# A change to a kernel

A Trainium2 kernel in Tile. Each change is traced through the code before it is run; then its result is given, and at the end why.

## The inputs

From the reference program:

~~~python
D_MODEL = 1024
BATCH = 1
SEQ = 512
DEPTH = 1
A_HEADS = 4
A_HEAD_DIM = 128
IDX_HEADS = 8
IDX_DIM = 64
TOPK_MAX = 256
B_HEADS = 4
B_KEY_DIM = 128
B_VAL_DIM = 128
B_CHUNK = 64
C_HEADS = 4
C_Q_RANK = 384
C_KV_RANK = 256
C_NOPE = 128
C_ROPE = 64
C_V = 128
ROPE_THETA = 10000.0
REL_BUCKETS = 32
REL_MAX_DIST = 128
D_FF = -(-8 * D_MODEL // (3 * 256)) * 256
QBLOCK = 128
EPS = 1e-6
N_BRANCH = 3
NEG_BIG = -1e30
LB_FLOOR = 1e-30
A_WIDTH = A_HEADS * A_HEAD_DIM
B_WIDTH = B_HEADS * B_VAL_DIM
C_WIDTH = C_HEADS * C_V
IN_SPLITS = (A_HEADS * A_HEAD_DIM, A_HEAD_DIM, A_HEAD_DIM,
             IDX_HEADS * IDX_DIM, IDX_DIM, IDX_HEADS,
             B_HEADS * B_KEY_DIM, B_HEADS * B_KEY_DIM,
             B_HEADS * B_VAL_DIM, B_HEADS * B_VAL_DIM,
             C_Q_RANK, C_KV_RANK, C_ROPE,
             N_BRANCH * D_MODEL)
IN_COLS = sum(IN_SPLITS)
kernel_name = 'hybrid_dsa_hgrn2_mla_block'
_drawn_inputs = setup_inputs
def setup_inputs(seed: int = 0) -> dict:
    key = jax.random.key(seed)
    ks = jax.random.split(key, 24)
    f32 = jnp.float32
    res_scale = (2 * DEPTH) ** -0.5
    def dense(k, shape, fan_in, scale=1.0):
        return jax.random.normal(k, shape, f32) * (scale * fan_in ** -0.5)
    def gain(k, shape):
        return 1.0 + 0.02 * jax.random.normal(k, shape, f32)
    x = jax.random.normal(ks[0], (BATCH, SEQ, D_MODEL), f32)
    offset = jax.random.randint(ks[1], (BATCH, 1), 0, 4096, dtype=jnp.int32)
    positions = offset + jnp.arange(SEQ, dtype=jnp.int32)[None, :]
    return {
        'x': x,
        'positions': positions,
        'w_in': dense(ks[2], (DEPTH, D_MODEL, IN_COLS), D_MODEL),
        'w_up_a': dense(ks[3], (DEPTH, A_WIDTH, D_MODEL), A_WIDTH),
        'w_up_b': dense(ks[4], (DEPTH, B_WIDTH, D_MODEL), B_WIDTH),
        'w_up_c': dense(ks[5], (DEPTH, C_WIDTH, D_MODEL), C_WIDTH),
        'w_out': dense(ks[6], (DEPTH, D_MODEL, D_MODEL), D_MODEL, res_scale),
        'mla_q_norm': gain(ks[7], (DEPTH, C_Q_RANK)),
        'mla_w_qb': dense(ks[8], (DEPTH, C_Q_RANK, C_HEADS * (C_NOPE + C_ROPE)), C_Q_RANK),
        'mla_kv_norm': gain(ks[9], (DEPTH, C_KV_RANK)),
        'mla_w_kvb': dense(ks[10], (DEPTH, C_KV_RANK, C_HEADS * (C_NOPE + C_V)), C_KV_RANK),
        'hgrn_lb_logits': 0.5 * jax.random.normal(ks[11], (DEPTH, B_HEADS * B_KEY_DIM), f32),
        'hgrn_out_norm': gain(ks[12], (DEPTH, B_VAL_DIM)),
        'rel_bias': 0.5 * jax.random.normal(ks[13], (REL_BUCKETS, A_HEADS), f32),
        'attn_norm': gain(ks[14], (DEPTH, D_MODEL)),
        'ffn_norm': gain(ks[15], (DEPTH, D_MODEL)),
        'w_ffn_gate': dense(ks[16], (DEPTH, D_MODEL, D_FF), D_MODEL),
        'w_ffn_up': dense(ks[17], (DEPTH, D_MODEL, D_FF), D_MODEL),
        'w_ffn_down': dense(ks[18], (DEPTH, D_FF, D_MODEL), D_FF, res_scale),
        'final_norm': gain(ks[19], (D_MODEL,)),
    }
def setup_inputs(seed=0):
    import zlib
    import numpy as np
    out = dict(_drawn_inputs(seed))
    spreads = {}
    factors = {'mla_q_norm': 8.0,
     'mla_kv_norm': 8.0,
     'hgrn_out_norm': 8.0,
     'attn_norm': 4.17,
     'ffn_norm': 5.267,
     'final_norm': 8.049,
     'rel_bias': 2.987}
    for name, (base, spread) in spreads.items():
        noise = np.random.default_rng([zlib.crc32(name.encode()), seed]).standard_normal(out[name].shape)
        drawn = base * np.exp(spread * noise) if base else spread * noise
        out[name] = __import__('jax').numpy.asarray(drawn.astype(out[name].dtype))
    for name, factor in factors.items():
        out[name] = (out[name] * factor).astype(out[name].dtype)
    return out
~~~

## The kernel

This version passes the check below. Parts that the changes do not touch are left out, as marked.

~~~python
from contextlib import ExitStack
import numpy as np
import concourse.bass as bass
import concourse.tile as tile
from concourse import mybir
from concourse._compat import with_exitstack
F32 = mybir.dt.float32
F32R = mybir.dt.float32r
I32 = mybir.dt.int32
I8 = mybir.dt.int8
BF16 = mybir.dt.bfloat16
AF = mybir.ActivationFunctionType
ALU = mybir.AluOpType
PSUM = bass.MemoryType.PSUM
T = 512
NT = 4
D = 1024
NF = 22
NG = 37
WARM = 11
PLAIN = (0, 1, 2, 13)
SLACK = 500.0
EPS = 1e-6
NEG = -1e30
GONE = -3e38
INV_FREQ = ['0x1.0000000000000p+0', '0x1.7ff2220000000p-1', '0x1.1feb340000000p-1', '0x1.afd1360000000p-2',
# ... lines 27 to 30 left out
            '0x1.9e7c6e0000000p-9', '0x1.36d21a0000000p-9', '0x1.d22a500000000p-10', '0x1.5d931c0000000p-10',
            '0x1.0624de0000000p-10', '0x1.8929180000000p-11', '0x1.26d42c0000000p-11', '0x1.ba2e4c0000000p-12',
            '0x1.4b96be0000000p-12', '0x1.f150280000000p-13', '0x1.74eea60000000p-13', '0x1.17a8e40000000p-13']
TWO_PI = (6.28125, 0.0019378662109375, -2.559031372584286e-06)
INV_TWO_PI = 0.15915494309189535
ROUND = 12582912.0
LOG_STEP = 7.694373607635498
LOG_SCALE = 0.0625 * float(np.exp(-0.504 / LOG_STEP))
PI_F = 3.1415925
C_AQ, C_AK, C_AV, C_IQ, C_IK, C_BQ, C_BF, C_BI, C_BG, C_CQ, C_CKV, C_KPE, C_G = (
    0, 512, 640, 768, 1280, 1352, 1864, 2376, 2888, 3400, 3784, 4040, 4104)
def _consts():
    f = np.zeros((128, 512 + 32), np.float32)
    p = np.arange(128)
    f[:, 384:512] = np.where(p[None, :] <= p[:, None], 0.0, NEG)
    f[:, 512:544] = np.array([float.fromhex(v) for v in INV_FREQ], np.float32)[None, :]
    lv = np.zeros((128, 5, 16), np.int32)
    q = np.arange(32)
    for n in range(5):
        h = 1 << n
        s, t = p[:, None] % 32, q[q % (2 * h) >= h][None, :]
        lv[:, n] = (s // (2 * h) == t // (2 * h)) & (s % (2 * h) < h)
    return f, lv.reshape(128, 80)
class Buf:
    def __init__(self, plan, cls, shape, dt, name):
        self.cls, self.shape, self.dt = cls, tuple(shape), dt
        self.slot, self.real, self.left, self.free_at, self.log = None, None, 0, 0.0, []
        plan.count += 1
        self.name = f"{name}_{plan.count}"
class View:
    def __init__(self, buf, idx, steps=()):
        self.buf, self.idx, self.steps = buf, idx, steps
    @property
    def shape(self):
        return (128,) + self.idx.shape
    def __getitem__(self, key):
        key = key if isinstance(key, tuple) else (key,)
        return View(self.buf, self.idx[key[1:]], self.steps + (lambda a: a[key],))
    def rearrange(self, pattern, **sizes):
        left, right = (p.strip() for p in pattern.split("->"))
        def groups(side):
            out, depth = [], None
            for w in side.replace("(", " ( ").replace(")", " ) ").split()[1:]:
                if w == "(":
                    depth = []
                elif w == ")":
                    out.append(depth)
                    depth = None
                elif depth is not None:
                    depth.append(w)
                else:
                    out.append([w])
            return out
        known = dict(sizes)
        for grp, n in zip(groups(left), self.idx.shape):
            for w in grp:
                if w in known:
                    n //= known[w]
            for w in grp:
                known.setdefault(w, n)
        atoms = [w for grp in groups(left) for w in grp]
        order = [atoms.index(w) for grp in groups(right) for w in grp]
        idx = self.idx.reshape([known[w] for w in atoms]).transpose(order)
        idx = idx.reshape([int(np.prod([known[w] for w in grp])) for grp in groups(right)])
        return View(self.buf, idx, self.steps + (lambda a: a.rearrange(pattern, **sizes),))
    def part(self, a, b):
        return View(self.buf, self.idx, self.steps + (lambda v: v[a:b],))
    def bitcast(self, dt):
        return View(self.buf, self.idx, self.steps + (lambda a: a.bitcast(dt),))
    def to_broadcast(self, shape):
        return View(self.buf, np.broadcast_to(self.idx, shape[1:]), self.steps + (lambda a: a.to_broadcast(shape),))
    def real(self):
        b = self.buf
        if b.real is None:
            pool, tag = b.slot
            b.real = pool.tile([128, *b.shape], b.dt, tag=tag, name=b.name)
        a = b.real
        for s in self.steps:
            a = s(a)
        return a
class Op:
    __slots__ = ("choices", "prio", "deps", "users", "ready", "bufs", "start", "end", "engine", "late")
TABLES = (AF.Exp, AF.Ln, AF.Sigmoid, AF.Silu, AF.Sin)
class Plan:
    LIMIT = {"sw": 18, "sf": 5, "fs": 8, "mm": 4, "up": 2, "ot": 2, "s": 3, "t": 3, "wh": 2, "wl": 2, "whx": 1, "wlx": 1,
             "sm": 5, "pT": 5, "mux": 5, "dist": 1, "bucket": 1, "bits": 1, "ah": 5, "al": 5}
    def __init__(self, slots):
        self.slots, self.ops, self.shift, self.count, self.gate = slots, [], 0, 0, None
    def tile(self, cls, shape, dt=F32, name="", tag=None):
        b = Buf(self, cls, shape, dt, name)
        b.tag = tag or cls
        return View(b, np.arange(int(np.prod(shape))).reshape(shape))
    def engine(self, name):
        plan = self
        class E:
            def __getattr__(self, method):
                return lambda *a, **k: plan.add([(name, method, a, k)])
        return E()
    def add(self, choices):
        op = Op()
        op.choices, op.prio = choices, self.shift + len(self.ops)
        op.deps, op.users, op.ready, op.bufs, op.late = set(), [], 0.0, [], 0
        _, method, a, k = choices[0]
        args = list(a) + list(k.values())
        outs = [k[n] for n in ("out", "accum_out") if n in k]
        if "out" not in k:
            outs.append(a[0])
        for v in args:
            if not isinstance(v, View):
                continue
            write = any(v is o for o in outs)
            b = v.buf
            mask = 0
            for i in np.unique(v.idx // 64) if b.cls != "bank" else (0,):
                mask |= 1 << int(i)
            keep = []
            for other, m, w in b.log:
                if m & mask and (write or w) and other is not op:
                    op.deps.add(other)
                if not (write and m | mask == mask):
                    keep.append((other, m, w))
            keep.append((op, mask, write))
            b.log = keep
            if b not in op.bufs:
                op.bufs.append(b)
                b.left += 1
        if self.gate:
            op.deps.add(self.gate)
        for d in op.deps:
            d.users.append(op)
        op.late = len(op.deps)
        self.ops.append(op)
        return op
    @staticmethod
    def cost(engine, method, a, k):
# ... lines 166 to 171 left out
        if engine == "PE":
            rhs = a[2]
            n = rhs.idx.size
            if method == "transpose":
                return 109.0
            if rhs.buf.dt == F32R:
                return n / 2.4 + 3 if n >= 256 else n * 4 / 2.4
            return n * 4 / 2.4
        if engine == "ACT":
            return n / 1.2 + (52 if psum else 93) + 93 * sum(isinstance(k.get(x), View) for x in ("scale", "bias")) + (92 if "accum_out" in k else 0)
        if engine == "DVE":
            if method == "reciprocal":
                return n * 8 / 0.96 + 68
            one = method in ("tensor_copy", "tensor_scalar") and not psum
            return n / (1.92 if one else 0.96) + 68 + (60 if method == "scalar_tensor_tensor" else 0)
        if method == "tensor_tensor" and k.get("op") == ALU.pow:
            return 165.0 * n + 300
        if method == "tensor_scalar":
            return n * 2.5 + 176 if k["op0"] in (ALU.is_le, ALU.is_equal, ALU.is_ge) else n * 0.832 + 162
        return n * 2.105 + 147
    def run(self):
        LAT = {"PE": 190.0, "SP": 0.0}
        engines = ("PE", "DVE", "ACT", "Pool", "SP")
        clock = {e: 0.0 for e in engines}
        avail = {e: [] for e in engines}
        dma, table = 0.0, None
        for op in self.ops:
            if not op.late:
                for c in op.choices:
                    avail[c[0]].append(op)
        order = []
        free = {c: [(0.0, s) for s in v] for c, v in self.slots.items()}
        held = {}
        left = len(self.ops)
        queue = sorted((o for o in self.ops if o.choices[0][0] == "SP"), key=lambda o: o.prio)
        def room(op):
            t = 0.0
            for b in op.bufs:
                if b.slot is None:
                    if not free[b.cls] or held.get(b.tag, 0) >= self.LIMIT.get(b.tag, 99):
                        return None
                    t = max(t, min(f for f, _ in free[b.cls]))
            return t
        while left:
            best = None
            for e in engines:
                tf = clock[e]
                opts = []
                for op in avail[e] if e != "SP" else queue[0:1]:
                    if op.late:
                        continue
                    r = room(op)
                    if r is not None:
                        opts.append((max(tf, op.ready, r), op.prio, op))
                if not opts:
                    continue
                o = min(opts, key=lambda o: o[:2])
                if best is None or o[0] < best[0]:
                    best = (o[0], e, o[2])
# ... lines 231 to 241 left out
            if e == "ACT" and len(c[2]) > 2 and c[2][2] in TABLES and c[2][2] != table:
                table = c[2][2]
                dur += 1280.0
            if e == "SP":
                queue.pop(0)
                clock[e] = start + 460.0
                dma = max(dma, start + 1100.0) + dur
                end = dma + 910.0
            else:
# ... lines 251 to 253 left out
                avail[x[0]].remove(op)
            for b in op.bufs:
                if b.slot is None:
                    i = min(range(len(free[b.cls])), key=lambda i: free[b.cls][i][0])
                    b.slot = free[b.cls].pop(i)[1]
                    held[b.tag] = held.get(b.tag, 0) + 1
                b.left -= 1
                b.free_at = max(b.free_at, end + LAT.get(e, 130.0))
                if not b.left:
                    free[b.cls].append((b.free_at, b.slot))
                    held[b.tag] -= 1
            for u in op.users:
                same = any(x[0] == e for x in u.choices)
                u.ready = max(u.ready, end + (0.0 if same and e == "PE" else LAT.get(e, 130.0)) + (
                    SLACK if not same and u.choices[0][0] == "PE" else 0.0))
                u.late -= 1
                if not u.late:
                    for x in u.choices:
                        avail[x[0]].append(u)
            order.append((op, c))
            left -= 1
        return order
    def emit(self, nc):
        real = {"PE": nc.tensor, "DVE": nc.vector, "ACT": nc.scalar, "Pool": nc.gpsimd, "SP": nc.sync}
        fix = lambda v: v.real() if isinstance(v, View) else v
        for op, (e, method, a, k) in self.run():
            getattr(real[e], method)(*[fix(v) for v in a], **{n: fix(v) for n, v in k.items()})
@with_exitstack
def block_kernel(ctx: ExitStack, tc: tile.TileContext, x, positions, w_in, w_up_a, w_up_b, w_up_c, w_out, mla_q_norm,
                 mla_w_qb, mla_kv_norm, mla_w_kvb, hgrn_lb_logits, hgrn_out_norm, rel_bias, attn_norm, ffn_norm,
                 w_ffn_gate, w_ffn_up, w_ffn_down, final_norm, consts_f, consts_i, out):
    nc = tc.nc
    slots = {}
    for cls, n in (("st", 24), ("raw", 3), ("big", 10), ("hT", 2), ("g", NG), ("bank", 8)):
        pool = ctx.enter_context(tc.tile_pool(name="p_" + cls, bufs=1, **(dict(space=PSUM) if cls == "bank" else {})))
        slots[cls] = [(pool, f"{cls}{i}") for i in range(n)]
    cpool = ctx.enter_context(tc.tile_pool(name="cpool", bufs=1))
    plan = Plan(slots)
    V, A, P, PE, SP = (plan.engine(e) for e in ("DVE", "ACT", "Pool", "PE", "SP"))
    names = [0]
    def nm(s):
        names[0] += 1
        return f"{s}{names[0]}"
    def g(shape=(128, 512), dt=F32, name="g"):
        return plan.tile("g", shape[1:], dt, name)
    def o8(dt=F32R, name="o8"):
        return plan.tile("big", (4, 512), dt, name, tag="o8")
    def st(n=1, name="st"):
        return plan.tile("st", (n,), F32, name)
    def const(shape, dt=F32, name="c"):
        v = plan.tile(nm("const"), shape, dt, name)
        slots[v.buf.cls] = [(cpool, v.buf.cls)]
        v.buf.left = 1
        return v
    def bank(tag, shape=(128, 512)):
        return plan.tile("bank", shape[1:], F32, "ps", tag=tag)
    f32 = lambda ap: ap.bitcast(F32)
    def bcast(ap_1d, n):
        return bass.AP(tensor=ap_1d.tensor, offset=ap_1d.offset, ap=[[0, 128], [1, n]])
    xt = []
    def load_x(t):
        xa = g(name="xa")
        xb = g(name="xb")
        SP.dma_start(xa, x[0, t * 128:(t + 1) * 128, 0:512])
        SP.dma_start(xb, x[0, t * 128:(t + 1) * 128, 512:1024])
        xt.append((xa, xb))
    ident = const((128,), F32, "ident")
    P.memset(ident, 0.0)
    P.affine_select(out=ident, in_=ident, compare_op=ALU.not_equal, fill=1.0, base=0, pattern=[[-1, 128]],
                    channel_multiplier=1)
    warm = bank("t")
    for _ in range(WARM):
        PE.matmul(warm[:, 0:128], ident, ident, start=True, stop=True)
    mhalf = const((8,), F32, "mhalf")
    P.memset(mhalf, -0.5)
    load_x(0)
    gn = (g(name="gna"), g(name="gnb"))
    for i in range(2):
        SP.dma_start(gn[i], bcast(attn_norm[0, i * 512:(i + 1) * 512], 512))
    class W:
        pass
    def unit(segs, kt, width, tag=""):
        w = W()
        w.kt = kt
        w.hi = plan.tile("big", (kt, width), F32R, "whi", tag="wh" + tag)
        w.lo = plan.tile("big", (kt, width), F32R, "wlo", tag="wl" + tag)
        kk = max(1, min(kt, 1024 // width))
        while kt % kk:
            kk -= 1
        for k0 in range(0, kt, kk):
            n = min(kk, kt - k0)
            raw = plan.tile("raw", (n, width), F32, "raw")
            for src, c0 in segs:
                cols = src.shape[-1] if len(src.shape) == 2 else src.shape[-1] * src.shape[-2]
                s = src[k0 * 128:(k0 + n) * 128]
                if len(src.shape) == 2:
                    SP.dma_start(raw[:, :, c0:c0 + cols], s.rearrange("(k p) c -> p k c", p=128))
                else:
                    for k in range(n):
                        SP.dma_start(
                            raw[:, k, c0:c0 + cols].rearrange("p (a b) -> p a b", b=src.shape[-1]),
                            s[k * 128:(k + 1) * 128])
            A.copy(w.hi[:, k0:k0 + n], raw)
            V.tensor_sub(w.lo[:, k0:k0 + n], raw, f32(w.hi[:, k0:k0 + n]))
        return w
    def mm3(o, lh, ll, rh, rl, first, last):
        PE.matmul(o, lh, rh, start=first, stop=False)
        PE.matmul(o, lh, rl, start=False, stop=False)
        PE.matmul(o, ll, rh, start=False, stop=last)
    def colsA(o, w, c0, h, kt, tt=slice(0, 512)):
        for k in range(kt):
            mm3(o[:, tt], w.hi[:, k, c0:c0 + 128], w.lo[:, k, c0:c0 + 128], h[0][:, k, tt], h[1][:, k, tt], k == 0,
                k == kt - 1)
    def rowsB(o, h, t, w, c0, n, kt, k0=0, first=True, last=True):
        tt = slice(t * 128, (t + 1) * 128)
        for k in range(kt):
            mm3(o, h[0][:, k0 + k, tt], h[1][:, k0 + k, tt], w.hi[:, k, c0:c0 + n], w.lo[:, k, c0:c0 + n],
                first and k == 0, last and k == kt - 1)
    def rstd(m, n, name="r"):
        r = st(n, name)
        P.tensor_tensor(r, m, mhalf[:, 0:n], op=ALU.pow)
        return r
    def rms2(ss, name):
        m = st(1, "ms")
        V.scalar_tensor_tensor(m, ss[:, 0:1], EPS, ss[:, 1:2], op0=ALU.add, op1=ALU.add)
        return rstd(m, 1, name)
    def rms(ss, n, name):
        m = st(n, "ms")
        V.tensor_scalar(m, ss, EPS, None, op0=ALU.add)
        return rstd(m, n, name)
    def split_ps(hi_ap, lo_ap, pst):
        A.copy(hi_ap, pst)
        V.tensor_sub(lo_ap, pst, f32(hi_ap))
    hT = (plan.tile("hT", (8, 512), F32R, "hT_hi"), plan.tile("hT", (8, 512), F32R, "hT_lo"))
# ... lines 388 to 405 left out
    def src(c0, n):
        return wi[:, c0:c0 + n]
# ... lines 408 to 414 left out
    def rows_group(segs, width, put):
        pst = [bank("mm") for _ in range(NT)]
        nk = min(8, 2048 // width)
        while 8 % nk:
            nk -= 1
        for k0 in range(0, 8, nk):
            w = unit([(s[k0 * 128:(k0 + nk) * 128], c) for s, c in segs], nk, width)
            for t in range(NT):
                rowsB(pst[t][:, :width], hT, t, w, 0, width, nk, k0=k0, first=k0 == 0, last=k0 + nk == 8)
        for t in range(NT):
            put(t, pst[t])
    ikh = g(dt=F32R, name="ikh")
    ikl = (g(dt=F32R, name="ike"), g(dt=F32R, name="iko"))
    def two_parts(hi, los, pt, tt):
        A.copy(hi[:, tt], pt)
        for e, lo in enumerate(los):
            a, b = (0, 64) if e == 0 else (64, 128)
            V.tensor_sub(lo[:, tt].part(a, b), pt.part(a, b), f32(hi[:, tt]).part(a, b))
    def zeros(los):
        for e, lo in enumerate(los):
            for c in range(0, 512, 256):
                A.copy(lo[:, c:c + 256].part(*((64, 128), (0, 64))[e]), cm[:, 0:256].part(*((64, 128), (0, 64))[e]))
    def put1(t, p):
        A.copy(va[:, t], p[:, 0:128])
        ikz = g((128, 2, 64), name="ikz")
        for e in range(2):
            A.copy(ikz[:, e], p[:, 128:192])
        A.copy(iw[:, t], p[:, 192:200])
        A.copy(kpn[:, t], p[:, 200:264])
        pt = bank("t", (128, 128))
        PE.transpose(pt, ikz.rearrange("p a b -> p (a b)"), ident)
        two_parts(ikh, ikl, pt, slice(t * 128, (t + 1) * 128))
    def put4(t, p):
        cq[t] = g((128, 384), name="cq")
        A.copy(cq[t], p[:, 0:384])
    def put3(t, p):
        ckk[t] = g((128, 256), name="ckk")
        A.copy(ckk[t], p[:, 0:256])
    cqp = [bank("mm") for _ in range(NT)]
    wcq = []
    def cq_half(e):
        wcq.append(unit([(src(C_CQ, 384)[512 * e:512 * e + 512], 0)], 4, 384))
    def cq_mm(t, e):
        rowsB(cqp[t][:, :384], hT, t, wcq[e], 0, 384, 4, k0=4 * e, first=e == 0, last=e == 1)
# ... lines 459 to 481 left out
    SP.dma_start(invf, consts_f[:, 512:544])
    ci = const((5, 16), I8, "ci")
    cw = g((128, 5, 16), I32, "cw")
    SP.dma_start(cw.rearrange("p a b -> p (a b)"), consts_i)
    A.copy(ci, cw)
    id32 = const((1, 32), F32, "id32")
    for i in range(4):
        A.copy(id32[:, 0].part(32 * i, 32 * i + 32), ident[:, 32 * i:32 * i + 32].part(32 * i, 32 * i + 32))
    pos_i = const((4,), I32, "pos_i")
    SP.dma_start(pos_i, positions[0].rearrange("(a p) -> p a", p=128))
    posr_i = g(dt=I32, name="posr_i")
    SP.dma_start(posr_i, bass.AP(tensor=positions.tensor, offset=positions.offset, ap=[[0, 128], [1, 512]]))
    rb = const((32, 4), F32, "rb")
    SP.dma_start(rb.rearrange("p b h -> p (b h)"),
                 bass.AP(tensor=rel_bias.tensor, offset=rel_bias.offset, ap=[[0, 128], [1, 128]]))
    lbl = const((4,), F32, "lbl")
    SP.dma_start(lbl, hgrn_lb_logits[0].rearrange("(a p) -> p a", p=128))
    hgn = const((1,), F32, "hgn")
    SP.dma_start(hgn, hgrn_out_norm[0].rearrange("(p a) -> p a", a=1))
    qng = g((128, 384), name="qng")
    SP.dma_start(qng, bcast(mla_q_norm[0], 384))
    kvg = g((128, 256), name="kvg")
    SP.dma_start(kvg, bcast(mla_kv_norm[0], 256))
    zeros(ikl)
    rows_group([(src(C_AV, 128), 0), (src(C_IK, 72), 128), (src(C_KPE, 64), 200)], 264, put1)
    pos_f = const((4,), F32, "pos_f")
    V.tensor_copy(pos_f, pos_i)
    posr = g(name="posr")
    V.tensor_copy(posr, posr_i)
    sncs = g((128, 2, 4, 32), name="sncs")
    sn, cs = sncs[:, 0], sncs[:, 1]
    ang = g((128, 4, 32), name="ang")
    for t in range(NT):
        V.tensor_scalar(ang[:, t], invf, pos_f[:, t:t + 1], None, op0=ALU.mult)
    kk_ = g((128, 4, 32), name="kk")
    V.tensor_scalar(kk_, ang, INV_TWO_PI, ROUND, op0=ALU.mult, op1=ALU.add)
    V.tensor_scalar(kk_, kk_, ROUND, None, op0=ALU.subtract)
    for c in TWO_PI:
        V.scalar_tensor_tensor(ang, kk_, -c, ang, op0=ALU.mult, op1=ALU.add)
    V.tensor_scalar(ang, ang, PI_F, -PI_F, op0=ALU.min, op1=ALU.max)
    A.activation(sn, ang, AF.Sin)
    A.activation(cs, ang, AF.Sin, scale=0.5)
    V.tensor_mul(cs, cs, cs)
    V.tensor_scalar(cs, cs, -2.0, 1.0, op0=ALU.mult, op1=ALU.add)
    lbe = const((4,), F32, "lbe")
    V.tensor_sub(lbe, lbl, lbl)
    A.activation(lbe, lbe, AF.Exp)
    lbr = const((4,), F32, "lbr")
    V.reciprocal(lbr, lbe)
    V.tensor_mul(lbe, lbe, lbr)
    lb = const((4,), F32, "lb")
    V.tensor_sub(lb, lbe, lbe)
    lbm = const((4,), F32, "lbm")
    V.tensor_scalar(lbm, lb, 1e-30, None, op0=ALU.max)
    om = const((4,), F32, "om")
    V.tensor_scalar(om, lb, -1.0, 1.0, op0=ALU.mult, op1=ALU.add)
    rbd = const((16, 4), F32, "rbd")
    rb2 = rb.rearrange("p (k two) h -> p k two h", two=2)
    V.tensor_sub(rbd, rb2[:, :, 1], rb2[:, :, 0])
    cqT = (o8(name="cqT_hi"), o8(name="cqT_lo"))
    ckT = (o8(name="ckT_hi"), o8(name="ckT_lo"))
    kph = g(dt=F32R, name="kph")
    kpl = (g(dt=F32R, name="kpe"), g(dt=F32R, name="kpo"))
    zeros(kpl)
    def rope(dst, a, heads, t):
        c = cs[:, t:t + 1].to_broadcast([128, heads, 32]) if heads > 1 else cs[:, t:t + 1]
        s = sn[:, t:t + 1].to_broadcast([128, heads, 32]) if heads > 1 else sn[:, t:t + 1]
        tmp = g((128, heads, 64), name="rt")
        V.tensor_mul(dst[:, :, 0:32], a[:, :, 0:32], c)
        V.tensor_mul(tmp[:, :, 0:32], a[:, :, 32:64], s)
        V.tensor_mul(dst[:, :, 32:64], a[:, :, 32:64], c)
        V.tensor_mul(tmp[:, :, 32:64], a[:, :, 0:32], s)
        V.tensor_sub(dst[:, :, 0:32], dst[:, :, 0:32], tmp[:, :, 0:32])
        V.tensor_add(dst[:, :, 32:64], dst[:, :, 32:64], tmp[:, :, 32:64])
# ... lines 556 to 593 left out
    IDX_SCALE = float(np.float32((64 ** -0.5) * (8 ** -0.5)))
    for i in range(1, NT):
        S = 128 * (i + 1)
        sc = g(name="score")
        score[i] = sc
        for h in range(8):
            p = bank("s")
            q = iqT[h][:, i * 128:(i + 1) * 128]
            PE.matmul(p[:, :S], q, ikh[:, :S], start=True, stop=False)
            PE.matmul(p[:, :S], q, ikl[h % 2][:, :S], start=False, stop=True)
            rl = g(name="rl")
            A.activation(rl[:, :S], p[:, :S], AF.Relu)
            if h == 0:
                V.tensor_scalar(sc[:, :S], rl[:, :S], iw[:, i, 0:1], None, op0=ALU.mult)
            else:
                V.scalar_tensor_tensor(sc[:, :S], rl[:, :S], iw[:, i, h:h + 1], sc[:, :S], op0=ALU.mult, op1=ALU.add)
        V.scalar_tensor_tensor(sc[:, :S], sc[:, :S], IDX_SCALE, cm[:, 512 - S:512], op0=ALU.mult, op1=ALU.add)
    def topk_round(i):
        S = 128 * (i + 1)
        m8 = st(8, "m8")
        V.max(m8, score[i][:, :S])
        V.match_replace(score[i][:, :S], m8, score[i][:, :S], GONE)
    bias = {}
    def bias_unit(parts, heads):
        n = sum(128 * (i + 1) for i, _ in parts)
        d = plan.tile("g", (512,), F32, "dist", tag="dist")[:, :n]
        for i, c in parts:
            V.tensor_scalar(d[:, c:c + 128 * (i + 1)], posr[:, 0:128 * (i + 1)], -1.0, pos_f[:, i:i + 1], op0=ALU.mult,
                            op1=ALU.add)
        b = plan.tile("g", (512,), F32, "bucket", tag="bucket")[:, :n]
        V.tensor_scalar(b, d, 16.0, LOG_SCALE, op0=ALU.max, op1=ALU.mult)
        A.activation(b, b, AF.Ln)
        V.tensor_scalar(b, b, LOG_STEP, ROUND, op0=ALU.mult, op1=ALU.add)
        V.tensor_scalar(b, b, ROUND, 0.0, op0=ALU.subtract, op1=ALU.max)
        V.tensor_scalar(d, d, 0.0, 16.0, op0=ALU.max, op1=ALU.min)
        V.scalar_tensor_tensor(b, b, 15.0, d, op0=ALU.min, op1=ALU.add)
        bits = plan.tile("g", (4, 512), I8, "bits", tag="bits")
        for k in (4, 3, 2, 1):
            V.tensor_scalar(bits[:, k - 1, :n], b, float(1 << k), None, op0=ALU.is_ge)
            V.scalar_tensor_tensor(b, bits[:, k - 1, :n], -float(1 << k), b, op0=ALU.mult, op1=ALU.add)
        per = 512 // n
        for h0 in range(0, 4, per):
            stack = []
            for k in range(16):
                leaf = plan.tile("g", (per, n), F32, "mux", tag="mux" if k else "g")
                for e in range(per):
                    dk, tk = rbd[:, k, h0 + e:h0 + e + 1], rb[:, 2 * k, h0 + e:h0 + e + 1]
                    plan.add([("ACT", "activation", (leaf[:, e], b, AF.Identity), dict(scale=dk, bias=tk)),
                              ("DVE", "tensor_scalar", (leaf[:, e], b, dk, tk), dict(op0=ALU.mult, op1=ALU.add))])
                stack.append(leaf)
                lev = 0
                while k >> lev & 1:
                    top = stack.pop()
                    m = bits[:, lev:lev + 1, :n]
                    V.copy_predicated(stack[-1], m.to_broadcast([128, per, n]) if per > 1 else m, top)
                    lev += 1
            for e in range(per):
                for i, c in parts:
                    bias[h0 + e, i] = stack[0][:, e, c:c + 128 * (i + 1)]
    def block_mask(i):
        S = 128 * (i + 1)
        if i == 0:
            n = cm[:, 384:512]
        else:
            n = g(name="neg")[:, :S]
            V.tensor_scalar(n, score[i][:, :S], -2e38, NEG, op0=ALU.is_gt, op1=ALU.mult)
        for h in range(4):
            V.tensor_add(bias[h, i], bias[h, i], n)
    plan.shift += 1000000
    for i in range(1, NT):
        for _ in range(16):
            topk_round(i)
    plan.shift -= 1000000
    def background(fn, *a):
        plan.shift += 1000000
        plan.gate = plan.ops[-1]
        fn(*a)
        plan.gate = None
        plan.shift -= 1000000
    background(bias_unit, [(3, 0)], range(4))
    SC_C = float(np.float32(192 ** -0.5))
    wq = mla_w_qb[0].rearrange("k (h c) -> k h c", c=192)
    wk = mla_w_kvb[0].rearrange("k (h c) -> k h c", c=256)
    w = unit([(wq[:, :, 0:128], 0)], 3, 512)
    qnT = []
    for h in range(4):
        p = bank("mm")
        colsA(p, w, 128 * h, cqT, 3)
        q = g(name="qnT")
        A.activation(q, p, AF.Copy, scale=SC_C)
        qnT.append(q)
    w = unit([(wk[:, :, 0:128], 0)], 2, 512)
    knT = []
# ... lines 687 to 719 left out
    def soft(p, i, addend=None):
        S = 128 * (i + 1)
        s = plan.tile("g", (512,), F32, "sm", tag="sm")
# ... lines 723 to 738 left out
        pT = plan.tile("g", (512,), F32, "pT", tag="pT")
        A.copy(pT[:, :S], pt[:, :S])
        return pT
    def attend(h, logits, addend, value, dst):
        ot = bank("ot")
        for i in range(NT):
            S = 128 * (i + 1)
            p = bank("s")
            logits(p, i, S)
            pT = soft(p, i, addend(i, S))
            for j in range(i + 1):
                PE.matmul(ot[:, i * 128:(i + 1) * 128], value(j), pT[:, j * 128:(j + 1) * 128], start=j == 0,
                          stop=j == i)
        split_ps(dst[0][:, h], dst[1][:, h], ot)
    background(bias_unit, [(2, 0), (0, 384)], range(4))
    ocT = (o8(name="oc_hi"), o8(name="oc_lo"))
    def c_logits(h):
        def f(p, i, S):
            tt = slice(i * 128, (i + 1) * 128)
            n = max(S, 256)
            PE.matmul(p[:, :n], qpT[:, h, tt], kph[:, :n], start=True, stop=False)
            PE.matmul(p[:, :n], qpT[:, h, tt], kpl[h % 2][:, :n], start=False, stop=False)
            PE.matmul(p[:, :S], qnT[h][:, tt], knT[h][:, :S], start=False, stop=True)
        return f
    for h in range(4):
        attend(h, c_logits(h), lambda i, S: cm[:, 512 - S:512], lambda j, h=h: vc[j][:, h * 128:(h + 1) * 128], ocT)
    fT, kT, qT = {}, {}, {}
    def b_f(h, p):
        fT[h] = g(name="fT")
        kT[h] = g(name="kT")
        A.activation(fT[h], p, AF.Sigmoid)
        A.activation(kT[h], p, AF.Sigmoid, scale=-1.0)
        V.tensor_scalar(fT[h], fT[h], om[:, h:h + 1], lbm[:, h:h + 1], op0=ALU.mult, op1=ALU.add)
        V.tensor_scalar(kT[h], kT[h], om[:, h:h + 1], None, op0=ALU.mult)
    def b_q(h, p):
        qT[h] = g(name="qT")
        A.activation(qT[h], p, AF.Copy, scale=float(np.float32(128 ** -0.5)))
    def put2(t, p):
        bi[t] = g(name="bi")
        A.copy(bi[t], p)
    def put5(t, p):
        bgt[t] = g(name="bgt")
        A.activation(bgt[t], p, AF.Silu)
    background(bias_unit, [(1, 0)], range(4))
    rows_group([(src(C_BI, 512), 0)], 512, put2)
    rows_group([(src(C_BG, 512), 0)], 512, put5)
    obT = (o8(name="ob_hi"), o8(name="ob_lo"))
    def hgrn_pair(hs):
        qp, at, ac, tt_ = {}, {}, {}, {}
        for h in hs:
# ... lines 789 to 792 left out
            for c in range(4):
                for i in range(4):
                    m = 128 * c + 32 * i
                    PE.matmul(pd[:, c].part(32 * i, 32 * i + 32), kT[h][:, m:m + 32], qT[h][:, m:m + 32], start=True,
                              stop=True)
            V.tensor_mul(ac[h], pd, id32.to_broadcast([128, 4, 32]))
# ... lines 799 to 852 left out
        for h in hs:
# ... lines 854 to 883 left out
            pf = pt.rearrange("p a b -> p (a b)")
            A.activation(obT[0][:, h], pf, AF.Copy, scale=hgn)
            V.scalar_tensor_tensor(obT[1][:, h], pf, hgn, f32(obT[0][:, h]), op0=ALU.mult, op1=ALU.subtract)
    for pr in range(2):
        w = unit([(src(C_BF + 256 * pr, 256), 0)], 8, 256)
# ... lines 889 to 892 left out
        w = unit([(src(C_BQ + 256 * pr, 256), 0)], 8, 256)
        for c in range(2):
            p = bank("mm")
            colsA(p, w, 128 * c, hT, 8)
            b_q(2 * pr + c, p)
        hgrn_pair((2 * pr, 2 * pr + 1))
    aqT = []
    for u in range(2):
        w = unit([(src(C_AQ + 256 * u, 256), 0)], 8, 256)
        for c in range(2):
            p = bank("mm")
            colsA(p, w, 128 * c, hT, 8)
            q = g(name="aqT")
            A.activation(q, p, AF.Copy, scale=float(np.float32(128 ** -0.5)))
            aqT.append(q)
    w = unit([(src(C_AK, 128), 0)], 8, 128)
    p = bank("mm")
# ... lines 910 to 912 left out
    mixed = [None] * 8
    def branch(n, wu, o, first):
        wuu = None
        for u in range(4):
# ... lines 917 to 938 left out
    def a_logits(h):
        def f(p, i, S):
            PE.matmul(p[:, :S], aqT[h][:, i * 128:(i + 1) * 128], akT[:, :S], start=True, stop=True)
        return f
    for h in range(4):
        attend(h, a_logits(h), lambda i, S, h=h: bias[h, i], lambda j: va[:, j], oaT)
# ... lines 945 to 951 left out
    def acc8(hi_of, lo_of, wsrc, nk, tail):
        us = nk // 2
        held = []
        for u in range(us):
            w = unit([(wsrc[u * 256:(u + 1) * 256], 0)], 2, 1024)
            if u >= us - tail:
                held.append((u, w))
                continue
            for t in range(NT):
                for half in range(2):
                    yield_mm(t, half, [(u, w)], u == 0, False, hi_of, lo_of)
        return held
    def yield_mm(t, half, lst, first, last, hi_of, lo_of):
        tt = slice(t * 128, (t + 1) * 128)
        cc = slice(half * 512, (half + 1) * 512)
        for n, (u, w) in enumerate(lst):
            for k in range(2):
                kk = 2 * u + k
                mm3(banks[half][t], hi_of(kk)[:, tt], lo_of(kk)[:, tt], w.hi[:, k, cc], w.lo[:, k, cc],
                    first and n == 0 and k == 0, last and n == len(lst) - 1 and k == 1)
    mh = lambda k: mx[k // 4][0][:, k % 4]
    ml = lambda k: mx[k // 4][1][:, k % 4]
    held = acc8(mh, ml, w_out[0], 8, 2)
# ... lines 975 to 977 left out
    h2 = (plan.tile("hT", (8, 512), F32R, "h2_hi"), plan.tile("hT", (8, 512), F32R, "h2_lo"))
    hf = [plan.tile("big", (8, 256), F32, "hf", tag="o8") for _ in range(2)]
# ... lines 980 to 990 left out
    ff = {}
    def ffn_mm(f, parts):
        if f not in ff:
            w = unit([(w_ffn_gate[0][:, f * 128:(f + 1) * 128], 0), (w_ffn_up[0][:, f * 128:(f + 1) * 128], 128)], 8, 256,
                     "x" if f < 2 else "")
            ff[f] = (w, bank("mm"), bank("mm"))
        w, p1, p2 = ff[f]
        for tt in parts:
            colsA(p1, w, 0, h2, 8, tt)
            colsA(p2, w, 128, h2, 8, tt)
# ... lines 1001 to 1003 left out
    def sums():
        y = [[hf[t][:, 4 * k:4 * k + 4] for t in range(2)] for k in range(2)]
        t12 = plan.tile("big", (2, 4, 256), F32, "t12", tag="o8")
        t34 = plan.tile("big", (2, 4, 256), F32, "t34", tag="o8")
# ... lines 1008 to 1012 left out
        for n, tf in enumerate((t12, t34)):
            hi = plan.tile("big", (2, 4, 256), F32R, "th", tag="o8")
            lo = plan.tile("big", (2, 4, 256), F32R, "tl", tag="o8")
# ... lines 1016 to 1020 left out
    def block(k, t):
        return h2[0][:, k, t], h2[1][:, k, t]
    def ffn_seven(wsrc, f, tsum):
        t1, t2, t3, t4 = tsum
        x = []
        for e in range(2):
            raw = plan.tile("raw", (4, 256), F32, "raw")
            SP.dma_start(raw, wsrc[0][512 * e:512 * e + 512, f * 128:f * 128 + 256].rearrange("(k p) c -> p k c", p=128))
            x.append([raw[:, :, 0:128], raw[:, :, 128:256]])
        def two(v):
            hi = plan.tile("g", (4, 128), F32R, "sh", tag="sw")
            lo = plan.tile("g", (4, 128), F32R, "sl", tag="sw")
            A.copy(hi, v)
            V.tensor_sub(lo, v, f32(hi))
            return hi, lo
        def add(method, a, b):
            o = plan.tile("g", (4, 128), F32, "sf", tag="sf")
            getattr(V, method)(o, a, b)
            return o
        def prod(o, wt, h):
            for k in range(4):
                mm3(o, wt[0][:, k], wt[1][:, k], h[0][:, k], h[1][:, k], k == 0, k == 3)
# ... lines 1043 to 1084 left out
        parts = (a[:, 0:256], a[:, 256:512], b[:, 0:256], b[:, 256:512])
# ... lines 1086 to 1097 left out
    def a_part(k, e):
        if k not in ahl:
            hi = plan.tile("g", (512,), F32R, "ah", tag="ah")
            lo = plan.tile("g", (512,), F32R, "al", tag="al")
            A.copy(hi, act[k])
            V.tensor_sub(lo, act[k], f32(hi))
            ahl[k] = (hi, lo)
        return ahl[k][e]
    banks = [[bank("mm") for _ in range(NT)], [bank("s"), bank("s"), bank("t"), bank("t")]]
    ah = lambda k: a_part(k, 0)
    al = lambda k: a_part(k, 1)
    held = acc8(ah, al, w_ffn_down[0], NF, 2)
# ... lines 1110 to 1136 left out
_INS = ['x', 'positions', 'w_in', 'w_up_a', 'w_up_b', 'w_up_c', 'w_out', 'mla_q_norm', 'mla_w_qb', 'mla_kv_norm',
        'mla_w_kvb', 'hgrn_lb_logits', 'hgrn_out_norm', 'rel_bias', 'attn_norm', 'ffn_norm', 'w_ffn_gate', 'w_ffn_up',
        'w_ffn_down', 'final_norm']
def kernel(**inputs):
# ... lines 1141 to 1143 left out
    arrays, args = {}, []
    given = [(n, np.ascontiguousarray(inputs[n])) for n in _INS] + list(zip(("consts_f", "consts_i"), _consts()))
    for name, a in given:
        arrays[f"in_{name}"] = a
        args.append(nc.dram_tensor(f"in_{name}", a.shape, mybir.dt.from_np(a.dtype), kind="ExternalInput").ap())
    args.append(nc.dram_tensor("out_0", (1, T, D), F32, kind="ExternalOutput").ap())
# ... lines 1150 to 1154 left out
~~~

## The check

Each version is built for the chip and then run in the instruction-level simulator with its race detector on. The run must end, and the outputs must be finite and agree with the reference within bounds. A version can fail by a data race, a semaphore race, a deadlock, NaN or inf, wrong values, a read of memory that it has not written, or a refusal by the build. The simulator fills memory that was never written with NaN and refuses most reads of bytes that still belong to an earlier tile. Tile gives a tile its slot at its first write; tiles of one tag take their slots in the order in which the code first writes them, while other ready work may be reordered; a deadlock over slots is found when the kernel is built. The race detector takes semaphore waits and drains, with what follows from them, as order. Queue order serves between TensorE's matmuls and transposes, except in the row-tile case below; on another engine it does not order a compute instruction's write after an earlier compute instruction's read, whatever the distance. It also counts as data races, when nothing orders them, two engines on one PSUM bank and 32-partition quadrant, reads included; two matmuls from different row tiles of one tiling mode into one bank and quadrant; and two Pool instructions in which different Q7 cores both read or both write the same 16 partitions, the cores being counted from each operand's start partition. A wait on an engine's compute instruction covers its earlier compute instructions. Most reads of SBUF or PSUM bytes last written under another tensor's name are refused, padding included.

## Change 1, to the kernel above

~~~diff
--- before.py
+++ after.py
@@ -34,16 +34,19 @@
 TWO_PI = (6.28125, 0.0019378662109375, -2.559031372584286e-06)
 INV_TWO_PI = 0.15915494309189535
 ROUND = 12582912.0
-LOG_STEP = 7.694373607635498
-LOG_SCALE = 0.0625 * float(np.exp(-0.504 / LOG_STEP))
+BOUNDS = tuple(range(1, 17)) + tuple(int(np.ceil(16 * 8 ** (k / 16))) for k in range(1, 16))
+TL = 640
 PI_F = 3.1415925
 C_AQ, C_AK, C_AV, C_IQ, C_IK, C_BQ, C_BF, C_BI, C_BG, C_CQ, C_CKV, C_KPE, C_G = (
     0, 512, 640, 768, 1280, 1352, 1864, 2376, 2888, 3400, 3784, 4040, 4104)
 def _consts():
-    f = np.zeros((128, 512 + 32), np.float32)
+    f = np.zeros((128, 512 + 32 + TL), np.float32)
     p = np.arange(128)
     f[:, 384:512] = np.where(p[None, :] <= p[:, None], 0.0, NEG)
     f[:, 512:544] = np.array([float.fromhex(v) for v in INV_FREQ], np.float32)[None, :]
+    d = 511 - np.arange(TL)
+    f[:32, 544:] = p[:32, None] == np.sum(d[None, :] >= np.array(BOUNDS)[:, None], 0)[None, :]
+    f[32, 544:1056] = np.arange(512)
     lv = np.zeros((128, 5, 16), np.int32)
     q = np.arange(32)
     for n in range(5):
@@ -113,7 +116,7 @@
 TABLES = (AF.Exp, AF.Ln, AF.Sigmoid, AF.Silu, AF.Sin)
 class Plan:
     LIMIT = {"sw": 18, "sf": 5, "fs": 8, "mm": 4, "up": 2, "ot": 2, "s": 3, "t": 3, "wh": 2, "wl": 2, "whx": 1, "wlx": 1,
-             "sm": 5, "pT": 5, "mux": 5, "dist": 1, "bucket": 1, "bits": 1, "ah": 5, "al": 5}
+             "sm": 5, "pT": 5, "ah": 5, "al": 5}
     def __init__(self, slots):
         self.slots, self.ops, self.shift, self.count, self.gate = slots, [], 0, 0, None
     def tile(self, cls, shape, dt=F32, name="", tag=None):
@@ -132,8 +135,9 @@
         op.deps, op.users, op.ready, op.bufs, op.late = set(), [], 0.0, [], 0
         _, method, a, k = choices[0]
         args = list(a) + list(k.values())
-        outs = [k[n] for n in ("out", "accum_out") if n in k]
-        if "out" not in k:
+        outs = [k[n] for n in ("out", "accum_out") if n in k] + k.get("outs", [])
+        args += k.get("outs", [])
+        if "out" not in k and "outs" not in k:
             outs.append(a[0])
         for v in args:
             if not isinstance(v, View):
@@ -184,6 +188,8 @@
                 return n * 8 / 0.96 + 68
             one = method in ("tensor_copy", "tensor_scalar") and not psum
             return n / (1.92 if one else 0.96) + 68 + (60 if method == "scalar_tensor_tensor" else 0)
+        if method == "branch":
+            return 1500.0
         if method == "tensor_tensor" and k.get("op") == ALU.pow:
             return 165.0 * n + 300
         if method == "tensor_scalar":
@@ -205,12 +211,13 @@
         left = len(self.ops)
         queue = sorted((o for o in self.ops if o.choices[0][0] == "SP"), key=lambda o: o.prio)
         def room(op):
-            t = 0.0
+            t, need = 0.0, {}
             for b in op.bufs:
                 if b.slot is None:
-                    if not free[b.cls] or held.get(b.tag, 0) >= self.LIMIT.get(b.tag, 99):
+                    need[b.cls] = need.get(b.cls, 0) + 1
+                    if len(free[b.cls]) < need[b.cls] or held.get(b.tag, 0) >= self.LIMIT.get(b.tag, 99):
                         return None
-                    t = max(t, min(f for f, _ in free[b.cls]))
+                    t = max(t, sorted(f for f, _ in free[b.cls])[need[b.cls] - 1])
             return t
         while left:
             best = None
@@ -257,6 +264,7 @@
                     i = min(range(len(free[b.cls])), key=lambda i: free[b.cls][i][0])
                     b.slot = free[b.cls].pop(i)[1]
                     held[b.tag] = held.get(b.tag, 0) + 1
+            for b in op.bufs:
                 b.left -= 1
                 b.free_at = max(b.free_at, end + LAT.get(e, 130.0))
                 if not b.left:
@@ -277,6 +285,9 @@
         real = {"PE": nc.tensor, "DVE": nc.vector, "ACT": nc.scalar, "Pool": nc.gpsimd, "SP": nc.sync}
         fix = lambda v: v.real() if isinstance(v, View) else v
         for op, (e, method, a, k) in self.run():
+            if method == "branch":
+                k["body"](nc, *[fix(v) for v in a], *[fix(v) for v in k["outs"]])
+                continue
             getattr(real[e], method)(*[fix(v) for v in a], **{n: fix(v) for n, v in k.items()})
 @with_exitstack
 def block_kernel(ctx: ExitStack, tc: tile.TileContext, x, positions, w_in, w_up_a, w_up_b, w_up_c, w_out, mla_q_norm,
@@ -324,6 +335,12 @@
     warm = bank("t")
     for _ in range(WARM):
         PE.matmul(warm[:, 0:128], ident, ident, start=True, stop=True)
+    dpool = ctx.enter_context(tc.tile_pool(name="dpool", bufs=1, space=bass.MemoryType.DRAM))
+    def dram(n, name):
+        v = plan.tile(nm("dram"), (n,), F32, name)
+        slots[v.buf.cls] = [(dpool, v.buf.cls)]
+        v.buf.left = 1
+        return v
     mhalf = const((8,), F32, "mhalf")
     P.memset(mhalf, -0.5)
     load_x(0)
@@ -494,6 +511,22 @@
     rb = const((32, 4), F32, "rb")
     SP.dma_start(rb.rearrange("p b h -> p (b h)"),
                  bass.AP(tensor=rel_bias.tensor, offset=rel_bias.offset, ap=[[0, 128], [1, 128]]))
+    rbk = const((4,), F32, "rbk")
+    SP.dma_start(rbk.part(0, 32), rel_bias)
+    oh = (g(name="oh"), g((128, 128), name="oh"))
+    tb = (g(name="tb"), g((128, 128), name="tb"))
+    table, skew = dram(TL, "table"), dram(4 * TL, "skew")
+    for n, (a, b) in enumerate(((0, 512), (512, TL))):
+        SP.dma_start(oh[n].part(0, 32), consts_f[0:32, 544 + a:544 + b])
+        p = bank("t")[:, 0:b - a].part(0, 4)
+        PE.matmul(p, rbk.part(0, 32), oh[n].part(0, 32), start=True, stop=True)
+        A.copy(tb[n].part(0, 4), p)
+        SP.dma_start(table[:, a:b].part(0, 4), tb[n].part(0, 4))
+    SP.dma_start(skew, View(table.buf, table.idx, (
+        lambda a: bass.AP(tensor=a.tensor, offset=a.offset, ap=[[0, 128], [1, 4 * TL]]),)))
+    line = g(name="line")
+    SP.dma_start(line, bass.AP(tensor=consts_f.tensor, offset=consts_f.offset + 32 * consts_f.shape[1] + 544,
+                               ap=[[0, 128], [1, 512]]))
     lbl = const((4,), F32, "lbl")
     SP.dma_start(lbl, hgrn_lb_logits[0].rearrange("(a p) -> p a", p=128))
     hgn = const((1,), F32, "hgn")
@@ -508,6 +541,12 @@
     V.tensor_copy(pos_f, pos_i)
     posr = g(name="posr")
     V.tensor_copy(posr, posr_i)
+    ext = [const((1,), F32, "ext") for _ in range(2)]
+    odd = const((1,), I32, "odd")
+    jkp = g(name="jkp")
+    for e, u, v in ((ext[0], posr, line), (ext[1], line, posr)):
+        V.tensor_tensor_reduce(out=jkp, in0=u, in1=v, scale=1.0, scalar=-3e38, op0=ALU.subtract, op1=ALU.max, accum_out=e)
+    V.scalar_tensor_tensor(odd, ext[0], -1.0, ext[1], op0=ALU.mult, op1=ALU.not_equal)
     sncs = g((128, 2, 4, 32), name="sncs")
     sn, cs = sncs[:, 0], sncs[:, 1]
     ang = g((128, 4, 32), name="ang")
@@ -535,9 +574,6 @@
     V.tensor_scalar(lbm, lb, 1e-30, None, op0=ALU.max)
     om = const((4,), F32, "om")
     V.tensor_scalar(om, lb, -1.0, 1.0, op0=ALU.mult, op1=ALU.add)
-    rbd = const((16, 4), F32, "rbd")
-    rb2 = rb.rearrange("p (k two) h -> p k two h", two=2)
-    V.tensor_sub(rbd, rb2[:, :, 1], rb2[:, :, 0])
     cqT = (o8(name="cqT_hi"), o8(name="cqT_lo"))
     ckT = (o8(name="ckT_hi"), o8(name="ckT_lo"))
     kph = g(dt=F32R, name="kph")
@@ -614,42 +650,43 @@
         V.max(m8, score[i][:, :S])
         V.match_replace(score[i][:, :S], m8, score[i][:, :S], GONE)
     bias = {}
-    def bias_unit(parts, heads):
-        n = sum(128 * (i + 1) for i, _ in parts)
-        d = plan.tile("g", (512,), F32, "dist", tag="dist")[:, :n]
-        for i, c in parts:
-            V.tensor_scalar(d[:, c:c + 128 * (i + 1)], posr[:, 0:128 * (i + 1)], -1.0, pos_f[:, i:i + 1], op0=ALU.mult,
-                            op1=ALU.add)
-        b = plan.tile("g", (512,), F32, "bucket", tag="bucket")[:, :n]
-        V.tensor_scalar(b, d, 16.0, LOG_SCALE, op0=ALU.max, op1=ALU.mult)
-        A.activation(b, b, AF.Ln)
-        V.tensor_scalar(b, b, LOG_STEP, ROUND, op0=ALU.mult, op1=ALU.add)
-        V.tensor_scalar(b, b, ROUND, 0.0, op0=ALU.subtract, op1=ALU.max)
-        V.tensor_scalar(d, d, 0.0, 16.0, op0=ALU.max, op1=ALU.min)
-        V.scalar_tensor_tensor(b, b, 15.0, d, op0=ALU.min, op1=ALU.add)
-        bits = plan.tile("g", (4, 512), I8, "bits", tag="bits")
-        for k in (4, 3, 2, 1):
-            V.tensor_scalar(bits[:, k - 1, :n], b, float(1 << k), None, op0=ALU.is_ge)
-            V.scalar_tensor_tensor(b, bits[:, k - 1, :n], -float(1 << k), b, op0=ALU.mult, op1=ALU.add)
-        per = 512 // n
-        for h0 in range(0, 4, per):
-            stack = []
-            for k in range(16):
-                leaf = plan.tile("g", (per, n), F32, "mux", tag="mux" if k else "g")
-                for e in range(per):
-                    dk, tk = rbd[:, k, h0 + e:h0 + e + 1], rb[:, 2 * k, h0 + e:h0 + e + 1]
-                    plan.add([("ACT", "activation", (leaf[:, e], b, AF.Identity), dict(scale=dk, bias=tk)),
-                              ("DVE", "tensor_scalar", (leaf[:, e], b, dk, tk), dict(op0=ALU.mult, op1=ALU.add))])
-                stack.append(leaf)
-                lev = 0
-                while k >> lev & 1:
-                    top = stack.pop()
-                    m = bits[:, lev:lev + 1, :n]
-                    V.copy_predicated(stack[-1], m.to_broadcast([128, per, n]) if per > 1 else m, top)
-                    lev += 1
-            for e in range(per):
-                for i, c in parts:
-                    bias[h0 + e, i] = stack[0][:, e, c:c + 128 * (i + 1)]
+    def load_bias():
+        b3 = [g(name="bias3") for _ in range(4)]
+        b20 = [g(name="bias2") for _ in range(4)]
+        b1 = [g((128, 2, 256), name="bias1") for _ in range(2)]
+        for h in range(4):
+            bias[h, 3], bias[h, 2], bias[h, 0] = b3[h], b20[h][:, 0:384], b20[h][:, 384:512]
+            bias[h, 1] = b1[h // 2][:, h % 2]
+        keys = [(h, i) for i in (3, 2, 1, 0) for h in range(4)]
+        for h, i in keys:
+            S = 128 * (i + 1)
+            first = TL * h + 511 - 128 * i
+            SP.dma_start(bias[h, i], View(skew.buf, np.arange(S), (
+                lambda a, first=first, S=S: bass.AP(tensor=a.tensor, offset=a.offset + first,
+                                                    ap=[[4 * TL - 1, 128], [1, S]]),)))
+        scr = [g(name="scr") for _ in range(4)]
+        def general(nc, odd, posr, pos_f, rb, *tiles):
+            q = nc.gpsimd
+            r = q.value_load(odd[0:1, 0:1])
+            with tc.If(r != 0):
+                for i in range(NT):
+                    S = 128 * (i + 1)
+                    d, w, e, u = (v[:, :S] for v in tiles[:4])
+                    q.tensor_scalar(d, posr[:, :S], -1.0, pos_f[:, i:i + 1], op0=ALU.mult, op1=ALU.add)
+                    bh = [t for t, k in zip(tiles[4:], keys) if k[1] == i]
+                    for h in range(4):
+                        q.tensor_scalar(bh[h], d, 1.0, rb[:, 0, h:h + 1], op0=ALU.is_lt, op1=ALU.mult)
+                    q.tensor_scalar(w, d, float(BOUNDS[0]), None, op0=ALU.is_ge)
+                    for k in range(1, 32):
+                        if k < 31:
+                            q.tensor_scalar(e, d, float(BOUNDS[k]), None, op0=ALU.is_ge)
+                            q.tensor_tensor(w, w, e, op=ALU.subtract)
+                        for h in range(4):
+                            q.tensor_scalar(u, w, rb[:, k, h:h + 1], None, op0=ALU.mult)
+                            q.tensor_tensor(bh[h], bh[h], u, op=ALU.add)
+                        w, e = e, w
+        plan.add([("Pool", "branch", (odd, posr, pos_f, rb), dict(
+            body=general, outs=scr + [bias[k] for k in keys]))])
     def block_mask(i):
         S = 128 * (i + 1)
         if i == 0:
@@ -670,7 +707,6 @@
         fn(*a)
         plan.gate = None
         plan.shift -= 1000000
-    background(bias_unit, [(3, 0)], range(4))
     SC_C = float(np.float32(192 ** -0.5))
     wq = mla_w_qb[0].rearrange("k (h c) -> k h c", c=192)
     wk = mla_w_kvb[0].rearrange("k (h c) -> k h c", c=256)
@@ -750,7 +786,6 @@
                 PE.matmul(ot[:, i * 128:(i + 1) * 128], value(j), pT[:, j * 128:(j + 1) * 128], start=j == 0,
                           stop=j == i)
         split_ps(dst[0][:, h], dst[1][:, h], ot)
-    background(bias_unit, [(2, 0), (0, 384)], range(4))
     ocT = (o8(name="oc_hi"), o8(name="oc_lo"))
     def c_logits(h):
         def f(p, i, S):
@@ -779,7 +814,6 @@
     def put5(t, p):
         bgt[t] = g(name="bgt")
         A.activation(bgt[t], p, AF.Silu)
-    background(bias_unit, [(1, 0)], range(4))
     rows_group([(src(C_BI, 512), 0)], 512, put2)
     rows_group([(src(C_BG, 512), 0)], 512, put5)
     obT = (o8(name="ob_hi"), o8(name="ob_lo"))
@@ -896,6 +930,7 @@
             colsA(p, w, 128 * c, hT, 8)
             b_q(2 * pr + c, p)
         hgrn_pair((2 * pr, 2 * pr + 1))
+    load_bias()
     aqT = []
     for u in range(2):
         w = unit([(src(C_AQ + 256 * u, 256), 0)], 8, 256)
~~~

### Trace

1. The hunks, in order.
- Constants: `LOG_STEP` and `LOG_SCALE` go; `BOUNDS` (31 thresholds) and `TL = 640` come.
- `_consts`: `f` widens to 1184 columns, with a one-hot in rows 0-31, columns 544:1184, and a ramp in row 32, columns 544:1056.
- `LIMIT` loses tags mux, dist, bucket, bits.
- `add` counts `outs` as written views.
- `cost` gains "branch".
- `room` counts the slots needed per class.
- `run` assigns all slots before releasing any.
- `emit` calls `k["body"]` for a branch.
- A DRAM pool `dpool` and the helper `dram`.
- `rbk`, `oh`, `tb`, two banks of tag "t", DRAM `table` [128,640] and `skew` [128,2560], and `line`.
- `ext`, `odd`, `jkp` on VectorE.
- `rbd` goes.
- `bias_unit` becomes `load_bias`: 10 bias tiles, 4 `scr` tiles, 16 DMAs, one Pool `tc.If`.
- Three `background(bias_unit, ...)` calls go; `load_bias()` comes after the `hgrn_pair` loop.

2. Do the thresholds match the old buckets? The old slope 7.694 equals 16/ln 8, so a distance d ≥ 16 has bucket 16 + floor(16·ln(d/16)/ln 8), capped at 31. `BOUNDS[16:]` is ceil of 16·8^(k/16): 18.2, 20.7, 23.6, 26.9, 30.6, 34.9, 39.7, 45.3, 51.5, 58.7, 66.8, 76.1, 86.7, 98.7, 112.4, giving 19, 21, 24, 27, 31, 35, 40, 46, 52, 59, 67, 77, 87, 99, 113. The value nearest an integer is 98.70 to 34.90 territory, never closer than 0.09, so ceil is unambiguous. d = 0 counts 0, d = 16 counts 16, d = 19 counts 17, d = 511 counts 31, and negative d counts 0 as the old clamp `max(d, 0)` did. The old −0.504 offset lowers the boundary by 0.004 of a bucket; d = 35 sits at 6.023 and d = 27 at 4.026, both above that margin. The buckets agree.

3. The table. `rbk.part(0, 32)` receives `rel_bias` [32,4]. `PE.matmul(p, rbk.part(0, 32), oh[n].part(0, 32), start=True, stop=True)` has K = 32, M = 4, and N = 512 for n = 0, N = 128 for n = 1. Each fits one bank and every operand starts at partition 0. Only the written partitions are read. The matmul covers only row group 0, but each `bank("t")` is its own tile, and Tile orders the reuse of a slot. `A.copy(tb[n].part(0, 4), p)` reads 4 partitions that the matmul wrote; the DMA source is `tb`, in SBUF. The result is table[h, c] = rel_bias[bucket(511 − c), h], a sum with one non-zero term.

4. The broadcast. `table` rows are 640 elements, so rows 0-3 are flat elements 0 to 2559. The source `[[0, 128], [1, 4 * TL]]` reads exactly those, written by the DMAs for columns 0:512 and 512:640. Rows 4-127 are never written and never read. The Trainium skill, "DMA: Bandwidth & Descriptors", lets a source repeat but warns that a destination must name each element once; `skew` is named once, whole. It also warns that one queue does not order a read after an earlier DMA's write. The order here has to come from Tile: the hand-built pattern keeps `tensor=a.tensor` of the pool tile, and the plan's view has `table.idx`, so it is emitted after both writers.

5. The skewed reads. The address is first + p·2559 + s, with first = 640h + 511 − 128i, which is row p, column 640h + 511 − 128i − p + s. So c = 511 − (128i + p − s), and d = 128i + p − s is query minus key. For i = 3, h = 0: c runs from 0 (p = 127, s = 0) to 638 (p = 0, s = 511). For i = 1: 256 to 638. For i = 0: 384 to 638. No read leaves its head's 640 columns. The largest address, h = 3, p = 127, is 1920 + 127 + 324993 + 511 = 327551, below 327680. The step 2559 lies on the DRAM side; the SBUF side is a plain slice. The plan's index `np.arange(S)` overlaps the mask of the whole write of `skew`, so the emission order holds.

6. Who writes the bias tiles? `b3[h]` is written whole by (h,3). `b20[h]` gets 0:384 from (h,2) and 384:512 from (h,0). `b1[h // 2][:, h % 2]` gets 256 columns each. All bytes that `block_mask` and `attend` read through `bias[h, i]` are written by these 16 DMAs, and `load_bias()` stands before the printed A attention. The calls of `block_mask` are left out.

7. The flag. The offset of `line` is 32·1184 + 544, the ramp 0..511. With positions = offset + arange, `ext[0]` = max(posr − line) = offset and `ext[1]` = −offset. `odd` = (−`ext[0]`) ≠ `ext[1]` = 0; for offset 0 the comparison is −0.0 against 0.0, arithmetic values that are equal. All SBUF inputs start at partition 0. Positions stay below 4608, exact in fp32. The VectorE neighbours `tensor_copy(posr, ...)`, the two reduces sharing `jkp`, and the read of `ext` are same-engine dependences on tracked tiles, which Tile guards. Whether `tensor_tensor_reduce` accepts subtract with max, the Trainium skill does not say; this stays open.

8. The branch. `value_load(odd[0:1, 0:1])` reads a written int32 and gives 0, so the body is skipped. The body must still build. It touches SBUF only, as the Trainium skill's "GPSIMD Engine Reference" requires, and all operands span 128 partitions from 0, so each Q7 core keeps its own 16. Were it taken: k = 1 forms w = (d≥1) − (d≥2), bucket 1; the swap makes w = (d≥2); k = 31 uses w = (d≥113). It would give the same values. The four `scr` tiles are first written inside the `If` and read only there. Whether a tile may receive its slot inside a conditional block is decided in the builder and stays open.

9. Slots. The branch holds 10 bias tiles, 4 `scr` and `posr`: 15 of NG = 37. `posr` is now live from the rope section to this point; before, it lived until the last `bias_unit`. The bias tiles lived longer before and are now loaded late. `room` asks for 4 free "g" slots at once, and the split loop in `run` keeps a slot freed by this op from going to another of its own buffers. The scores wait for `block_mask`, as before. SP issues strictly by priority, so the `aqT` weight DMAs queue behind the bias loads, which need only "g" slots that `hgrn_pair` frees without later DMAs in the printed lines. Parts of `run` and `cost` are left out. New constants add under 64 bytes of data per partition, while `rbd` gives back 256.

10. Removed blocks. `bias_unit` carried gates only for its own ops, and its users now depend on the DMAs and the branch through `outs`. `background` is merely no longer called with `bias_unit`.

11. Weighing. No printed line gives a wrong index, an unwritten read or an illegal operand. The riskiest new access is the skewed read of `skew`, closed by `first = TL * h + 511 - 128 * i` with step `4 * TL - 1`, which keeps c within 0..638. What remains possible is a build refusal of the reduce or the `If`, then a slot deadlock around `scr`; none is shown by the code. The forecast is a pass.

Verdict before the run: it passes the check (chance of passing: 57 in 100).

### Result

The version passed the check. It also gave the right result on a Trainium2 chip.

## Why change 1 passed

A near version deadlocked:

~~~text
DeadlockException: Deadlock detected!
Tile scr_689_2465 (needed by I-2477, InstTensorScalarPtr from kernel.py::683) is waiting for a slot of tag 'g1' of pool 'p_g' (bufs=1); all of that tag's slots are held by posr_130_325.
If the tiles on a line above must be live at the same time, raise bufs= for their tag or give some of them another tag.
  line 1183, in kernel: with tile.TileContext(nc) as tc:
~~~

From that version to this one:

~~~diff
--- before.py
+++ after.py
@@ -212,10 +212,11 @@
         queue = sorted((o for o in self.ops if o.choices[0][0] == "SP"), key=lambda o: o.prio)
         def room(op):
-            t = 0.0
+            t, need = 0.0, {}
             for b in op.bufs:
                 if b.slot is None:
-                    if not free[b.cls] or held.get(b.tag, 0) >= self.LIMIT.get(b.tag, 99):
+                    need[b.cls] = need.get(b.cls, 0) + 1
+                    if len(free[b.cls]) < need[b.cls] or held.get(b.tag, 0) >= self.LIMIT.get(b.tag, 99):
                         return None
-                    t = max(t, min(f for f, _ in free[b.cls]))
+                    t = max(t, sorted(f for f, _ in free[b.cls])[need[b.cls] - 1])
             return t
         while left:
@@ -264,4 +265,5 @@
                     b.slot = free[b.cls].pop(i)[1]
                     held[b.tag] = held.get(b.tag, 0) + 1
+            for b in op.bufs:
                 b.left -= 1
                 b.free_at = max(b.free_at, end + LAT.get(e, 130.0))
~~~

The change could most easily have broken at the Pool branch. It is one plan op that first writes four `scr` tiles while reading `posr` for the last printed time. In the kernel before the change each printed op names its output first, so the single loop in `run` gave the output its slot before it released an input.

In the near version that loop walked `op.bufs`, where the inputs `(odd, posr, pos_f, rb)` precede `outs`. `posr` reached `not b.left`, its slot went back by `free[b.cls].append((b.free_at, b.slot))`, and a later `scr` of the same op could pop it; likely it was among few free slots. The message names this pair: `scr_689_2465` waits for tag 'g1' (bufs=1), held by `posr_130_325`.

The rule comes from the message: tiles that must be live at the same time cannot share a `bufs=1` tag. Here `d`, the first `scr`, is written from `posr[:, :S]`, and `posr` is read again on every later `i` trip, after all four `scr` tiles are written. The build cannot place them, even though `odd` is 0 and the body is skipped.

The second `for b in op.bufs:` assigns every slot before releasing any. The `need` count in `room` makes sure four free "g" slots exist by then. The `If` body is not run on these inputs, and the chip run covers only the table path.

The trace in hindsight. The forecast was right. Step 9 decided it: it named the four-slot count in `room` and the split loop, the lines whose absence deadlocked the near version. Step 2 is false in two details that leave its conclusion standing: the threshold nearest an integer is 26.91 (0.09 below 27), not 98.70 or 34.90, and the old −0.504 offset raises the boundary by 0.004 of a bucket instead of lowering it. Step 9 rested partly on left-out lines of `run` and `cost`, and step 6 on unprinted `block_mask` calls. Step 2 inferred the bucket rule from the old kernel, since the reference formula is not printed. The result settles the doubts of steps 7 and 8: the build accepts `tensor_tensor_reduce` with subtract and max, and accepts tiles first written inside `tc.If`. Step 8's values for the taken branch are not run.

To carry over. When one planned op expands into several instructions that both first-write new tiles and last-read an old one, check that the allocator assigns all new slots before it releases any. Check also that it counts every new tile of a class against the free slots.
